# A change to a kernel

A Trainium2 kernel in raw Bass. Each change is traced through the code before it is run; then its result is given, and at the end why.

## The inputs

From the reference program:

~~~python
D_MODEL = 1024
BATCH = 1
SEQ = 512
DEPTH = 1
CTX_LEN = 256
GRID_W = 64
HEAD_DIM = 128
N_Q_HEADS = D_MODEL // HEAD_DIM
N_KV_HEADS = N_Q_HEADS // 4
GQA_GROUP = N_Q_HEADS // N_KV_HEADS
ROPE_AXIS_DIM = HEAD_DIM // 2
ROPE_THETA = 10000.0
Q_BLOCK = 128
CONV_DIM = D_MODEL
CONV_WIDTH = 31
PEER_HEADS = 8
PEER_N_KEYS = 128
PEER_EXPERTS = PEER_N_KEYS * PEER_N_KEYS
PEER_TOPK = 16
PEER_KEY_DIM = 256
PEER_HALF = PEER_KEY_DIM // 2
PEER_CHUNK = 128
N_MOD = 6
EPS = 1e-6
Q_W = N_Q_HEADS * HEAD_DIM
KV_W = N_KV_HEADS * HEAD_DIM
IN_SPLITS = (Q_W, Q_W + KV_W, Q_W + 2 * KV_W, Q_W + 2 * KV_W + 2 * CONV_DIM, Q_W + 2 * KV_W + 2 * CONV_DIM + D_MODEL)
IN_W = IN_SPLITS[-1] + D_MODEL
HEAD_DIM_2 = 64
MOBA_HEADS = D_MODEL // 128
MOBA_WIDTH = MOBA_HEADS * HEAD_DIM_2
DIFF_HEADS = D_MODEL // 256
DIFF_QK_WIDTH = DIFF_HEADS * 2 * HEAD_DIM_2
DIFF_VDIM = 2 * HEAD_DIM_2
DIFF_WIDTH = DIFF_HEADS * DIFF_VDIM
MIX_WIDTH = MOBA_WIDTH + DIFF_WIDTH
MOBA_BLOCK = 256
def setup_inputs(seed=0):
    out = dict(first_inputs(seed))
    for name, value in second_inputs(seed + 1).items():
        if name != "x":
            out[name + "_2"] = value
    return out
def setup_inputs(seed=0):
    import zlib
    import numpy as np
    out = dict(_drawn_inputs(seed))
    spreads = {}
    factors = {'ctx': 4.842,
     'b_mod': 3.986,
     'norm1_g': 3.053,
     'q_norm_g': 8.0,
     'k_norm_g': 8.0,
     'conv_b': 8.0,
     'conv_ln_g': 2.921,
     'conv_ln_b': 8.0,
     'norm_g_2': 4.241,
     'moba_q_norm_2': 8.0,
     'moba_k_norm_2': 8.0,
     'diff_q_norm_2': 7.897,
     'diff_k_norm_2': 8.0,
     'lambda_q1_2': 4.359,
     'lambda_k1_2': 3.419,
     'lambda_q2_2': 3.068,
     'lambda_k2_2': 8.0,
     'diff_subln_2': 24.776}
    for name, (base, spread) in spreads.items():
        noise = np.random.default_rng([zlib.crc32(name.encode()), seed]).standard_normal(out[name].shape)
        drawn = base * np.exp(spread * noise) if base else spread * noise
        out[name] = __import__('jax').numpy.asarray(drawn.astype(out[name].dtype))
    for name, factor in factors.items():
        out[name] = (out[name] * factor).astype(out[name].dtype)
    return out
~~~

## The kernel

This version passes the check below. Parts that the changes do not touch are left out, as marked.

~~~python
from collections import namedtuple
from contextlib import ExitStack
import numpy as np
import concourse.bass as bass
from concourse import mybir
F32 = mybir.dt.float32
F32R = mybir.dt.float32r
U32 = mybir.dt.uint32
ALU = mybir.AluOpType
ACT = mybir.ActivationFunctionType
AX = mybir.AxisListType.X
T = 512
D = 1024
# ... lines 14 to 16 left out
NRAW = 4
NRING = 5
MROW = 512
NG = 32
# ... lines 21 to 29 left out
for _name, _n in (("bmod", 48), ("n1", 8), ("n2", 8), ("convb", 8), ("lng", 8),
                  ("lnb", 8), ("ng2", 8), ("mqg", 1), ("mkg", 1), ("dqg", 1), ("dkg", 1),
                  ("taps", 31 * 8)):
# ... lines 33 to 37 left out
for _name, _n in (("qg", 128), ("kg", 128), ("subln", 128),
                  ("lq1", 64), ("lk1", 64), ("lq2", 64), ("lk2", 64)):
    ROW[_name] = (_at, _n)
# ... lines 41 to 70 stand in the diff
            p += [(w, 4 * g + j) for j in range(4)]
    for g in (0, 1, 2, 4, 5, 6, 3, 7):
        p += mv("w_in2", g)
    return p + mv("w_out2", 0) + mv("w_out2", 1)
PLAN = stream_plan()
CH = {key: n for n, key in enumerate(PLAN)}
RING = {}
for _n, _key in enumerate(PLAN):
# ... lines 79 to 83 left out
for _m in range(NPARK):
    for _n in range(12):
# ... lines 86 to 99 left out
def second_order():
    out = []
    for kind, units, fill, lag in (("m", 32, FILL_MOBA, 4), ("d", 16, FILL_DIFF, 7)):
        at = 0
        for n in range(units + lag):
# ... lines 105 to 112 left out
            if n < units:
                out.append((kind + "A", n))
                steps = 22 if kind == "m" else 12
# ... lines 116 to 121 left out
def psum_plan():
# ... lines 123 to 137 left out
    for n, key in enumerate(EARLY):
# ... lines 139 to 143 left out
        use(("qT", h), 6 + h % 2)
# ... lines 145 to 151 stand in the diff
            for i in range(2):
                use(("s", n + 2, i), 2 * (n % 2) + i)
        if job:
# ... lines 155 to 162 left out
    for cb in range(2, 8):
        use(("ao", cb), cb % 4)
    for w in ("co", "wo"):
        for cb in range(8):
# ... lines 167 to 202 left out
    for step in SECOND:
# ... lines 204 to 209 left out
        elif what in ("mA", "dA"):
# ... lines 211 to 213 left out
        elif what in ("mB", "dB"):
            use(("tp", what[0], n), 2)
        elif what in ("mC", "dC"):
# ... lines 217 to 224 left out
def ring_plan():
# ... lines 226 to 232 left out
    for n, key in enumerate(PLAN):
# ... lines 234 to 250 left out
        elif w in ("w_ao", "w_co", "w_o"):
            last(key, (w[2:] if w != "w_o" else "wo", i))
        elif w == "w_pq":
# ... lines 254 to 260 stand in the diff
USED = ring_plan()
MODS = {n: i + 1 for i, n in enumerate(n for n, key in enumerate(PLAN) if key[0] == "w_mod")}
# ... lines 263 to 265 left out
LOW = {}
_n = {"lo": 0, "lov": 0}
# ... lines 268 to 276 left out
SIGNALS = (
    "vecs", "ident", "iota", "rows", "cos", "sin", "ctx", "x", "crow", "modw0", "modw1", "modw2", "modw3", "modw4", "modw5", "modw6", "modw7",
    "raw0", "raw1", "raw2", "raw3", "pkg0", "pkg1", "pkg2", "sga", "sgc", "x1", "keys", "pk0", "pk1", "pk2",
    "wd0", "wd1", "early_g0", "early_w0", "early_w1",
# ... lines 281 to 287 stand in the diff
    "actg", "pnorm", "sc", "ssq", "kst", "sq", "gb", "pexp", "sgas", "sgcs", "sqc", "cRh", "mRh", "hch", "hxh", "h2h", "h3h",
# ... lines 289 to 291 left out
def build(nc, a, out):
    ctx = ExitStack()
    with ctx:
        s = {n: ctx.enter_context(nc.semaphore("s_" + n)) for n in SIGNALS}
        for i in range(8):
            s[f"full{i}"] = ctx.enter_context(nc.semaphore(f"s_full{i}"))
        full = [s[f"full{i}"] for i in range(8)]
        free = [ctx.enter_context(nc.semaphore(f"s_free{i}")) for i in range(8)]
        bank = [ctx.enter_context(nc.psum_tensor(f"bank{i}", [128, 512], F32)) for i in range(8)]
        def at(name, kb, shape, dt=F32):
            return nc.alloc_sbuf_tensor_at(name, shape, dt, offset=BASE + int(kb * KB))
        FB = 136
        vecs = at("vecs", 0, [128, NVEC])
        mod = at("mod", 1.5, [128, 48, 2])
        ident = at("ident", 2, [128, 128])
        ones = at("ones", 2.5, [128, 128])
# ... lines 308 to 315 left out
        XA, XB = (XAh, XAl), (XBh, XBl)
# ... lines 317 to 325 stand in the diff
        vt = at("vt", FB, [128, 6, 256])
# ... lines 327 to 335 left out
        cst = at("cst", FB + 62, [128, 4, 128])
        snt = at("snt", FB + 64, [128, 4, 128])
# ... lines 338 to 357 left out
        g2r = at("g2r", FB + 28, [128, 1024])
# ... lines 359 to 398 left out
        ssq, rs = sml[:, 0:8], sml[:, 8:16]
        a1, a1c, a2 = sml[:, 32:40], sml[:, 40:48], sml[:, 48:56]
# ... lines 401 to 403 left out
        def vec(name, i=0, n=1):
            o = VEC[name][0] + i
            return vecs[:, o:o + n]
# ... lines 407 to 417 left out
            return (pk if j < 52 else (pk[0], pk[1], pk3))[j % 3]
# ... lines 419 to 437 stand in the diff
                nonlocal made
                while made <= min(upto, len(PLAN) - 1):
                    n = made
                    if n >= NRAW:
                        if n - NRAW in MODS:
                            e.wait_ge(s["wmod"], MODS[n - NRAW])
                        else:
                            low, count = LOW[n - NRAW]
                            e.wait_ge(s[low], count)
                    e.dma_start(raw[:, n % NRAW, :], key_ap(PLAN[n])).then_inc(s[f"raw{n % NRAW}"], 16)
                    made += 1
# ... lines 449 to 455 left out
                e.dma_start(gd[j], pk_buf(j)[:, :]).then_inc(s[f"pk{j % 3}"], 16)
# ... lines 457 to 474 stand in the diff
                    store_gate(GATE_OF[n])
            for v, name, lo in ((sga, "sga", 0), (sgc, "sgc", 8)):
                if lo == 0:
                    for i in range(3):
# ... lines 479 to 485 stand in the diff
            e.wait_ge(s["cRv"], 4)
            e.wait_ge(s["cRg"], 4)
            e.dma_start(keys[:, :, :], a["keys"]).then_inc(s["keys"], 16)
            loads(CH["w_pq", 15] + 4)
# ... lines 490 to 552 left out
        def tensor_program(e):
# ... lines 554 to 558 left out
            def chunk(key):
                n = CH[key]
                low, count = LOW[n]
                e.wait_ge(s[low], count)
# ... lines 563 to 568 left out
            def blocks(name, k):
                if k in LOW_V:
                    e.wait_ge(s[name + "v"], LOW_V.index(k) + 1)
                else:
                    e.wait_ge(s[name + "g"], LOW_G.index(k) + 1)
# ... lines 574 to 582 left out
            def gemm_tok_chunk(key, q, work, X_of, ready=None):
                hi, lo = chunk(key)
                for n, tag in enumerate(work):
                    X, tb = X_of[n]
# ... lines 587 to 609 left out
            def cs_ready():
                e.wait_ge(s["cs"], 2)
            def xs_ready():
                e.wait_ge(s["ident"], 16)
                e.wait_ge(s["xs"], 4)
# ... lines 615 to 626 left out
            for h in range(2):
                for i, n0, nn in ((0, 0, 4), (1, 4, 2)):
                    o, done = hold(("kT", h, i))
                    if h == 0 and i == 0:
                        e.wait_ge(s["kn"], 1)
# ... lines 632 to 635 left out
            for h in range(8):
                o, done = hold(("qT", h))
                if h == 0:
                    e.wait_ge(s["qn"], 4)
# ... lines 640 to 660 left out
            def values1(n):
# ... lines 662 to 668 left out
# ... lines 669 to 675 stand in the diff
                if job:
                    gemm_T(job, XA, ("j", n))
# ... lines 678 to 680 left out
            def merge_att(cb):
# ... lines 682 to 703 stand in the diff
                else:
                    e.wait_ge(s["cRg"], k // 2 + 1)
            for cb in range(8):
                gemm_T(("w_co", cb), XA, ("co", cb), conv_ready if cb == 0 else None)
            def merged_ready(k):
                e.wait_ge(s["mRl"], k + 1)
# ... lines 710 to 747 left out
# ... lines 748 to 754 stand in the diff
                        for k in range(4):
                            t = e.matmul(o[:, k * 128:(k + 1) * 128], ones[:, :], dg[:, 4 * i + k, :],
# ... lines 757 to 798 left out
            for q in range(12):
                steps = parked(52 + q)
# ... lines 801 to 811 left out
            def second(p, j):
                hi, lo = chunk(("v", 4 * V_ORDER[p] + j))
                e.wait_ge(s["prodl"], 4 * p + j + 1)
                first, last = p == 0 and j == 0, p == NG - 1 and j == 3
# ... lines 816 to 931 left out
        def scalar_program(e):
            split = 0
            def ahead(last):
                nonlocal split
                while split <= min(last, len(PLAN) - 1):
                    n = split
                    split += 1
                    if n in MODS:
# ... lines 940 to 947 stand in the diff
                    e.activation(Rh[:, r % NRING, :], raw[:, n % NRAW, :], ACT.Copy).then_inc(s["hi"], 1)
            def root(name, v):
                e.wait_ge(s["var"], ROOTS[name])
                e.activation(v, v, ACT.Sqrt).then_inc(s["std"], 1)
            def high(name, X, off, n, tmp):
                for k in range(8):
                    u = USES[name, k]
                    e.wait_ge(free[u.bank], u.done)
                    e.activation(X[0][:, k, off:off + n], tmp[k % 4][:, 0:n], ACT.Copy).then_inc(s[name + "h"], 1)
# ... lines 957 to 964 stand in the diff
            n_sq = 0
            def square_sums(name, v, o, nb):
                nonlocal n_sq
                e.wait_ge(s[name], 16)
                for b in range(nb):
                    if n_sq:
                        e.wait_ge(s["ssq"], n_sq)
                    e.activation(junk[:, :], v[:, b, :], ACT.Square, accum_out=ssq[:, o + b:o + b + 1]
                                 ).then_inc(s["ssq"], 1)
# ... lines 974 to 983 stand in the diff
# ... lines 984 to 987 left out
            def queries_norm(tb):
                if tb >= 2:
                    e.wait_ge(s["qn"], tb - 1)
# ... lines 991 to 1013 left out
            def glu_gate(cb):
                u = USES[GLU[cb, 0]]
                e.wait_ge(full[u.bank], u.full)
                if cb >= 2:
                    e.wait_ge(s["conv"], cb - 1)
                e.activation(gb[cb % 2][:, 15:527], bank[u.bank][:, :], ACT.Sigmoid).then_inc(free[u.bank], 1)
            def gate(m):
                u = USES[GATES[m]]
                e.wait_ge(full[u.bank], u.full)
                if m == 5:
                    e.wait_ge(s["qn"], 4)
# ... lines 1025 to 1035 left out
            for h in range(2):
                for i, n0, nn in ((0, 0, 4), (1, 4, 2)):
                    u = USES["kT", h, i]
                    e.wait_ge(full[u.bank], u.full)
                    if h == 0 and i == 0:
                        e.wait_ge(s["qn"], 4)
# ... lines 1042 to 1047 left out
            def exps1(n):
# ... lines 1049 to 1053 left out
                e.wait_ge(s["neg"], n + 1)
# ... lines 1055 to 1078 left out
            def normed1(n):
                ks = sml[:, 104 + 8 * (n % 3):112 + 8 * (n % 3)]
                e.wait_ge(s["pinv"], n + 1)
                e.activation(P1[n % 3][:, :], P1[n % 3][:, :], ACT.Copy, scale=ks[:, 7:8]).then_inc(s["pnorm"], 1)
# ... lines 1083 to 1096 stand in the diff
                    gate(GATE_OF[n])
                elif job and job[1] >= 8:
                    glu_gate(job[1] - 8)
                if n >= 1 and (n - 1) % 2 == 1:
                    values1(n - 1)
            values1(31)
# ... lines 1103 to 1115 stand in the diff
                e.wait_ge(s["cn"], cb + 1)
                if cb >= 4:
                    if cb % 2:
                        e.wait_ge(s["cRv"], (cb - 4) // 2 + 1)
                    else:
                        e.wait_ge(s["cRg"], (cb - 4) // 2 + 1)
                e.activation(lt[i][:, :], cout[:, cb, :], ACT.Silu, bias=vec("lnb", cb), scale=vec("lng", cb)
# ... lines 1123 to 1138 stand in the diff
                if b:
# ... lines 1140 to 1144 left out
            def by_token(name, i, dst):
                u = USES[name, i]
                e.wait_ge(full[u.bank], u.full)
                e.activation(dst[:, 512 * i:512 * i + 512], bank[u.bank][:, :], ACT.Copy).then_inc(free[u.bank], 1)
# ... lines 1149 to 1160 stand in the diff
                if j >= 3:
# ... lines 1162 to 1345 left out
        def gpsimd_program(e):
            made = 0
            def lows(last):
                nonlocal made
                while made <= min(last, len(PLAN) - 1):
                    n = made
                    made += 1
                    if n in MODS or n in LOW_DVE:
                        continue
                    r = RING[n]
                    e.wait_ge(s["hi"], r + 1)
                    e.tensor_tensor(Rl[:, r % NRING, :], raw[:, n % NRAW, :], Rh[:, r % NRING, :].bitcast(F32),
                                    ALU.subtract).then_inc(s["lo"], 1)
            def low(name, X, off, n, tmp):
                for k in LOW_G:
                    e.wait_ge(s[name + "h"], k + 1)
                    e.tensor_tensor(X[1][:, k, off:off + n], tmp[k % 4][:, 0:n], X[0][:, k, off:off + n].bitcast(F32),
                                    ALU.subtract).then_inc(s[name + "g"], 1)
            lows(2)
# ... lines 1365 to 1379 stand in the diff
            e.wait_ge(free[6], USES["bp", 3].done)
# ... lines 1381 to 1415 left out
        def vector_program(e):
            n_own = 0
            def own(ins):
                nonlocal n_own
                n_own += 1
                ins.then_inc(s["dve"], 1)
                return n_own
            def after(count):
                e.wait_ge(s["dve"], count)
            def variance(name, dst, src, n):
                e.tensor_scalar(dst, src, 1.0 / n, EPS, ALU.mult, ALU.add).then_inc(s["var"], 1)
            def invert(name, v):
                e.wait_ge(s["std"], ROOTS[name])
                return own(e.reciprocal(v, v))
            def scale_vec(dst, part, stream, g):
# ... lines 1431 to 1443 stand in the diff
                        e.wait_ge(s[name + "h"], k - 3)
                        if k - 4 in LOW_G:
                            e.wait_ge(s[name + "g"], LOW_G.index(k - 4) + 1)
                        else:
                            e.wait_ge(s[name + "v"], LOW_V.index(k - 4) + 1)
                        if name == "h2" and k < 7:
                            e.wait_ge(s["xtb"], k - 3)
                        elif name == "h2":
                            y = USES["xt", 0]
                            e.wait_ge(full[y.bank], y.full)
                    if sft is None:
                        t = e.tensor_scalar(tmp[k % 4][:, 0:n], bank[u.bank][:, 0:n], scl[:, k:k + 1], None, ALU.mult)
                    else:
                        t = e.tensor_scalar(tmp[k % 4][:, 0:n], bank[u.bank][:, 0:n], scl[:, k:k + 1], sft[:, k:k + 1],
                                            ALU.mult, ALU.add)
                    t.then_inc(free[u.bank], 1)
                    if k >= 2:
                        low(k - 2)
                low(6)
                low(7)
            e.memset(ones[:, :], 1.0).then_inc(s["ones"], 1)
            def mod_row(w, i, m):
                return e.tensor_tensor_reduce(out=w, in0=w, in1=crow[:, i, :], scale=1.0, scalar=0.0, op0=ALU.mult,
                                              op1=ALU.add, accum_out=mod[:, m, i:i + 1])
            def dot(w, i, m):
                return e.tensor_tensor_reduce(out=dump[:, :], in0=w, in1=crow[:, i, :], scale=1.0, scalar=0.0,
                                              op0=ALU.mult, op1=ALU.add, accum_out=mod[:, m, i:i + 1])
# ... lines 1471 to 1501 stand in the diff
            after(scale_vec(a1c, 1, 1, "n1"))
            into_T("hc", XB, 0, 256, a1c, mod[:, 0:8, 1], tmps)
            e.wait_ge(s["cos"], 16)
            e.wait_ge(s["sin"], 16)
# ... lines 1506 to 1539 left out
            def keys_norm():
# ... lines 1541 to 1544 left out
                e.wait_ge(s["qn"], 3)
                rope(v4[:, 0:4, :, :], fold["kg"][0][:, :, :], fold["kg"][1][:, :, :]).then_inc(s["kn"], 1)
            def queries_norm(tb):
# ... lines 1548 to 1551 left out
                if tb:
                    e.wait_ge(s["qn"], tb)
                else:
                    after(max(t_fold, t_pad))
                if tb == 3:
                    e.wait_ge(s["kn"], 1)
                rope(q4, c[:, tb:tb + 1, :], sn[:, tb:tb + 1, :]).then_inc(s["qn"], 1)
            def glu_times(cb):
                u, g = USES[GLU[cb, 1]], USES[GLU[cb, 0]]
                gv = gb[cb % 2][:, 15:527]
                e.wait_ge(full[u.bank], u.full)
                e.wait_ge(free[g.bank], g.done)
                e.tensor_tensor(gv, gv, bank[u.bank][:, :], ALU.mult).then_inc(free[u.bank], 1)
            def modulation(m0, m1):
                for m in range(m0, m1):
# ... lines 1567 to 1584 stand in the diff
                e.wait_ge(free[u.bank], u.done)
                if cb == 0:
                    e.wait_ge(free[6], USES["qT", 6].done)
                    e.wait_ge(free[7], USES["qT", 7].done)
                t = own(e.tensor_scalar(o, g[:, 0:512], vec("taps", 31 * cb), vec("convb", cb), ALU.mult, ALU.add))
                for j in range(1, 31):
                    yield
                    after(t)
                    ins = e.scalar_tensor_tensor(out=o, in0=g[:, j:j + 512], scalar=vec("taps", 31 * cb + j), in1=o,
                                                 op0=ALU.mult, op1=ALU.add)
                    if j < 30:
                        t = own(ins)
# ... lines 1597 to 1605 stand in the diff
                e.wait_ge(full[u0.bank], u0.full)
                own(e.tensor_reduce(ks[:, 0:1], bank[u0.bank][:, :], AX, ALU.max))
                tap()
# ... lines 1609 to 1615 left out
                e.tensor_scalar(ks[:, 3:4], ks[:, 2:3], -SC1, None, ALU.mult).then_inc(s["neg"], 1)
            def finish1(n):
# ... lines 1618 to 1624 left out
                e.reciprocal(ks[:, 7:8], ks[:, 6:7]).then_inc(s["pinv"], 1)
                tap()
            def values_low(n):
# ... lines 1628 to 1630 left out
# ... lines 1631 to 1681 stand in the diff
            e.wait_ge(s["std"], ROOTS["conv"])
            e.reciprocal(rsd[:, :], rsd[:, :]).then_inc(free[u.bank], 1)
            e.wait_ge(free[u.bank], u.done)
            e.wait_ge(s["sub"], 8)
            for cb in range(8):
                e.tensor_tensor(cout[:, cb, :], cout[:, cb, :], rsd[:, :], ALU.mult).then_inc(s["cn"], 1)
                if cb % 2:
# ... lines 1689 to 1695 stand in the diff
                e.wait_ge(s["sgcs"], cb + 1)
                e.tensor_tensor(sgc[:, cb, :], sgc[:, cb, :], bank[u.bank][:, :], ALU.mult).then_inc(free[u.bank], 1)
# ... lines 1698 to 1703 stand in the diff
            e.wait_ge(s["cRh"], 8)
            after(t_mod)
            for cb in range(8):
                u = USES["wo", cb]
# ... lines 1708 to 1713 stand in the diff
                        u = USES[name, tb, i]
                        v = x1[:, tb, i * 512:(i + 1) * 512]
                        e.wait_ge(full[u.bank], u.full)
                        e.tensor_tensor(v, v, bank[u.bank][:, :], ALU.add).then_inc(free[u.bank], 1)
            e.wait_ge(s["x1"], 16)
            add_T("x1")
            for b in range(4):
                o = 128 + 2 * b
                e.wait_ge(s["sqd"], b + 1)
# ... lines 1723 to 1730 stand in the diff
# ... lines 1731 to 1918 left out
            e.tensor_tensor(x1[:, 0, :], x1[:, 0, :], yb[:, 0, :], ALU.add).then_inc(s["x2"], 1)
            for tb in range(3):
                for i in range(2):
# ... lines 1922 to 1924 left out
                    e.tensor_tensor(yb[:, tb + 1, h], bank[u.bank][:, :], g2r[:, h], ALU.mult).then_inc(free[u.bank], 1)
# ... lines 1926 to 2006 left out
            for step in SECOND:
# ... lines 2008 to 2059 left out
                elif what == "dD":
                    part = step[2]
# ... lines 2062 to 2089 left out
        def _(e):
            sync_program(e)
        @block.vector
        def _(e):
            vector_program(e)
        @block.scalar
        def _(e):
            scalar_program(e)
        @block.gpsimd
        def _(e):
            gpsimd_program(e)
        @block.tensor
        def _(e):
            tensor_program(e)
def kernel(**inp):
# ... lines 2105 to 2114 left out
    vec = {"bmod": colv(f["b_mod"]), "n1": colv(f["norm1_g"]),
# ... lines 2116 to 2118 left out
    for n, w in (("mqg", "moba_q_norm_2"), ("mkg", "moba_k_norm_2"), ("dqg", "diff_q_norm_2"),
                 ("dkg", "diff_k_norm_2")):
        vec[n] = np.tile(f[w].reshape(64, 1), (2, 1))
# ... lines 2122 to 2127 left out
    cos = np.concatenate([np.cos(ang_r)] * 2 + [np.cos(ang_c)] * 2, 1).astype(np.float32)
    sin = np.concatenate([-np.sin(ang_r), np.sin(ang_r), -np.sin(ang_c), np.sin(ang_c)], 1).astype(np.float32)
# ... lines 2130 to 2165 left out
~~~

## The check

Each version is built for the chip and then run in the instruction-level simulator with its race detector on. The run must end, and the outputs must be finite and agree with the reference within bounds. A version can fail by a data race, a semaphore race, a deadlock, NaN or inf, wrong values, a read of memory that it has not written, or a refusal by the build. The simulator fills memory that was never written with NaN and refuses most reads of bytes that still belong to an earlier tile.

## Change 1, to the kernel above

~~~diff
--- before.py
+++ after.py
@@ -41,30 +41,22 @@
     _at += _n
 NROW = _at
 def attention_jobs():
-    gates = [("w_g", m) for m in range(5, 16)]
-    jobs = [gates[0], None, gates[1], None]
-    for cb in range(2, 8):
-        jobs += [("w_u", 8 + cb), ("w_u", cb), None, gates[cb]]
-    jobs += [gates[8], gates[9], gates[10], None]
-    return list(zip(jobs, [int(n % 8 in (1, 4, 7)) for n in range(32)]))
+    jobs = [None] * 32
+    for cb, n in zip(range(2, 8), (5, 10, 14, 19, 23, 28)):
+        jobs[n], jobs[n + 1] = ("w_u", 8 + cb), ("w_u", cb)
+    for m, n in zip(range(5, 16), (0, 2, 3, 8, 12, 13, 17, 18, 22, 26, 27)):
+        jobs[n] = ("w_g", m)
+    return jobs
 EARLY = [("w_u", 8), ("w_u", 0), ("w_u", 9), ("w_u", 1)] + [("w_g", m) for m in range(5)]
 def stream_plan():
     def mv(w, g):
         return [(w, g, q) for q in range(4)]
-    p = mv("w_qkv", 0) + mv("w_qkv", 1)
-    step = 16
-    for n, key in enumerate(mv("w_qkv", 2) + EARLY):
-        p += [key]
-        if n < 10:
-            p += [("w_mod", step), ("w_mod", step + 1)]
-            step += 2
-    for job in attention_jobs():
-        p += [("w_mod", step + i) for i in range(job[1])]
-        p += [job[0]] if job[0] else []
-        step += job[1]
-    for w in ("w_ao", "w_co", "w_o"):
-        p += [(w, m) for m in range(8)]
-    p += [("w_pq", m) for m in range(16)]
+    p = mv("w_qkv", 0) + mv("w_qkv", 1) + mv("w_qkv", 2) + EARLY
+    p += [job for job in attention_jobs() if job]
+    for i, w in enumerate(("w_ao", "w_co", "w_o", "w_pq")):
+        for m in range(8):
+            p += [(w, m), ("w_mod", 16 + 8 * i + m)]
+    p += [("w_pq", m) for m in range(8, 16)]
     p += [("u", j) for j in range(4 * NPARK)]
     for m in range(NPARK):
         for w, g in (("u", NPARK + m), ("v", m), ("v", NPARK + m)):
@@ -145,7 +137,7 @@
     for n in range(2):
         for i in range(2):
             use(("s", n, i), 2 * (n % 2) + i)
-    for n, (job, steps) in enumerate(attention_jobs()):
+    for n, job in enumerate(attention_jobs()):
         use(("t", n, 0), 4)
         use(("t", n, 1), 5)
         if n + 2 < 32:
@@ -254,7 +246,7 @@
             last(key, ("pq", i))
         elif key in EARLY:
             last(key, ("e", EARLY.index(key)))
-    for n, (job, steps) in enumerate(attention_jobs()):
+    for n, job in enumerate(attention_jobs()):
         if job:
             last(job, ("j", n))
     return out
@@ -281,7 +273,7 @@
     "ga0", "ga1", "ga2", "ga3", "ga4", "ga5", "ga6", "wg0", "wg1", "gt0", "fin_g", "mrow", "out",
     "hi", "lo", "lov", "chunk", "wmod",
     "var", "std",
-    "dve", "ones", "cs", "xs", "neg", "pinv", "m1b", "kn", "qn", "conv", "sub", "cn", "mg", "mRl", "cRv",
+    "dve", "ones", "cs", "xs", "neg", "pinv", "m1b", "m1c", "kn", "qn", "conv", "sub", "cn", "mg", "mRl", "cRv",
     "hcv", "hxv", "h2v", "h3v", "h2s", "top", "weigh", "oh", "prod", "prodl", "h3s", "yb", "xn",
     "neg2", "diag", "eid", "sp", "x2", "pmix", "mixd", "gated", "expin", "lamin",
     "xtb",
@@ -317,9 +309,9 @@
         xs = at("xs", FB + 12, [128, 4, 1024])
         cs = at("cs", FB + 28, [128, 2, 1024])
         junk = at("junk", FB + 58, [128, 1024])
-        dump = at("dump", FB + 67, [128, 1024])
+        dump = at("dump", 100, [128, 1024])
         modw = [at(f"modw{i}", o, [128, 1024]) for i, o in enumerate(
-            [104 + 4 * i for i in range(8)] + [FB + 36 + 4 * i for i in range(5)] + [36, 40, 60])]
+            [104 + 4 * i for i in range(8)] + [FB + 36 + 4 * i for i in range(5)] + [FB + 62, FB + 67, FB + 58])]
         crow = at("crow", 64, [128, 2, 1024])
         tmps = [at(f"tmp{i}", FB + i, [128, 256]) for i in range(4)]
         tmps1 = [at(f"tmp{i}", FB + 2 * i - 4, [128, 512]) for i in range(4, 8)]
@@ -419,19 +411,15 @@
         def pk_stores(j):
             return [(s[f"pk{i}"], 16 * len(range(i, j, 3))) for i in range(3) if j > i]
         jobs = attention_jobs()
-        JOB = {n: CH[job] for n, (job, _) in enumerate(jobs) if job}
-        MS, _m = {}, 36
-        for _n, (_, _steps) in enumerate(jobs):
-            MS[_n] = list(range(_m, _m + _steps))
-            _m += _steps
-        GATES = [("e", 4 + m) for m in range(5)] + [("j", n) for n, (job, _) in enumerate(jobs) if job and job[0] == "w_g"]
-        GATE_OF = {n: int(job[1]) for n, (job, _) in enumerate(jobs) if job and job[0] == "w_g"}
+        JOB = {n: CH[job] for n, job in enumerate(jobs) if job}
+        GATES = [("e", 4 + m) for m in range(5)] + [("j", n) for n, job in enumerate(jobs) if job and job[0] == "w_g"]
+        GATE_OF = {n: int(job[1]) for n, job in enumerate(jobs) if job and job[0] == "w_g"}
         PKG = [m % 2 for m in range(4)] + [0] + [2] * 11
         PKG_N = [PKG[:m + 1].count(PKG[m]) for m in range(16)]
         GLU = {}
         for cb in range(8):
             for part, key in enumerate((("w_u", 8 + cb), ("w_u", cb))):
-                GLU[cb, part] = ("e", EARLY.index(key)) if cb < 2 else ("j", [job for job, _ in jobs].index(key))
+                GLU[cb, part] = ("e", EARLY.index(key)) if cb < 2 else ("j", jobs.index(key))
         def sync_program(e):
             made = 0
             def loads(upto):
@@ -457,18 +445,19 @@
             e.dma_start(vecs[:, :], a["vecs"]).then_inc(s["vecs"], 16)
             e.dma_start(crow[:, 0, :], a["crow"][0].partition_broadcast(128)).then_inc(s["crow"], 16)
             e.dma_start(crow[:, 1, :], a["crow"][1].partition_broadcast(128)).then_inc(s["crow"], 16)
-            for i in range(16):
-                if i == 4:
-                    e.dma_start(xs[:, :, :], a["x"].rearrange("(b p) d -> p b d", p=128)).then_inc(s["x"], 16)
-                e.dma_start(modw[i][:, :], a["w_mod"][(8 + i) % 16]).then_inc(s[f"modw{i // 2}"], 16)
-            e.dma_start(cs[:, :, :], a["ctx"].rearrange("(b p) d -> p b d", p=128)).then_inc(s["ctx"], 16)
+            e.dma_start(xs[:, :, :], a["x"].rearrange("(b p) d -> p b d", p=128)).then_inc(s["x"], 16)
+            for k in range(8):
+                for i in range(2):
+                    if k == 7 and i == 1:
+                        e.wait_ge(s["ssq"], 6)
+                    e.dma_start(modw[2 * k + i][:, :], a["w_mod"][8 * i + k]).then_inc(s[f"modw{k}"], 16)
+                if k == 3:
+                    e.dma_start(cs[:, :, :], a["ctx"].rearrange("(b p) d -> p b d", p=128)).then_inc(s["ctx"], 16)
             for n, key in enumerate(EARLY):
                 loads(CH[key] + 4)
                 if key[0] == "w_g":
                     store_gate(key[1])
             for n in range(32):
-                for m in MS[n]:
-                    loads(CH["w_mod", m] + 4)
                 if n in JOB:
                     loads(JOB[n] + 4)
                 if n in GATE_OF:
@@ -479,7 +468,7 @@
                         e.wait_ge(s[f"pkg{i}"], 16 * PKG.count(i))
                     e.wait_ge(free[7], USES["y", 31].done)
                 e.dma_start(v[:, :, :], gg[lo:lo + 8].rearrange("m p t -> p m t")).then_inc(s[name], 16)
-            loads(CH["w_co", 7] + 4)
+            loads(CH["w_o", 2])
             e.wait_ge(s["mRl"], 8)
             e.dma_start(x1[:, :, :], a["x"].rearrange("(b p) d -> p b d", p=128)).then_inc(s["x1"], 16)
             loads(CH["w_o", 7] + 4)
@@ -669,7 +658,7 @@
                 t.then_inc(done, 1)
             scores1(0)
             scores1(1)
-            for n, (job, steps) in enumerate(jobs):
+            for n, job in enumerate(jobs):
                 turn1(n)
                 if n + 2 < 32:
                     scores1(n + 2)
@@ -682,22 +671,22 @@
                 if cb == 0:
                     e.wait_ge(free[7], USES["y", 31].done)
                 gemm_T(("w_ao", cb), XB, ("ao", cb))
+            for cb in range(4):
+                merge_att(cb)
             o, done = hold(("mu",))
             e.wait_ge(s["ones"], 1)
             for cb in range(8):
                 e.wait_ge(s["conv"], cb + 1)
                 t = e.matmul(o[:, :], ones[:, :], cout[:, cb, :], start=(cb == 0), stop=(cb == 7))
             t.then_inc(done, 1)
-            merge_att(0)
-            merge_att(1)
+            merge_att(4)
+            merge_att(5)
             o, _ = hold(("var",))
             for cb in range(8):
                 e.wait_ge(s["sqc"], cb + 1)
                 e.matmul(o[:, :], ones[:, :], lt[cb % 4][:, :], start=(cb == 0), stop=(cb == 7)).then_inc(s["ltv"], 1)
-            merge_att(2)
-            merge_att(3)
-            for cb in range(4, 8):
-                merge_att(cb)
+            merge_att(6)
+            merge_att(7)
             def conv_ready(k):
                 if k % 2:
                     e.wait_ge(s["cRv"], k // 2 + 1)
@@ -748,7 +737,7 @@
             turned_back(7)
             for m in range(16):
                 gemm_T(("w_pq", m), XA, ("pq", m), (lambda k: blocks("h2", k)) if m == 0 else None)
-                if m == 3:
+                if m == 10:
                     e.wait_ge(s["diag"], 1)
                     for i in range(2):
                         o, done = hold(("g2", i))
@@ -940,8 +929,6 @@
                         continue
                     r = RING[n]
                     e.wait_ge(s[f"raw{n % NRAW}"], 16 * (n // NRAW + 1))
-                    if r in (3, 4):
-                        e.wait_ge(s["m1b"], 1)
                     if r >= NRING:
                         read, count = USED[BY_RING[r - NRING]]
                         e.wait_ge(s[read], count)
@@ -957,8 +944,6 @@
             e.dma_start(ident[:, :], a["ident"]).then_inc(s["ident"], 16)
             e.dma_start(iota[:, :], a["iota"].partition_broadcast(128)).then_inc(s["iota"], 16)
             e.dma_start(rows[:, :], a["rows"].partition_broadcast(128)).then_inc(s["rows"], 16)
-            e.dma_start(cst[:, :, :], a["cos"].rearrange("(b p) d -> p b d", p=128)).then_inc(s["cos"], 16)
-            e.dma_start(snt[:, :, :], a["sin"].rearrange("(b p) d -> p b d", p=128)).then_inc(s["sin"], 16)
             e.wait_ge(s["crow"], 32)
             for i in range(2):
                 e.activation(crow[:, i, :], crow[:, i, :], ACT.Silu).then_inc(s["sc"], 1)
@@ -974,10 +959,13 @@
                     n_sq += 1
             square_sums("x", xs, 0, 4)
             root("x", rs[:, 0:4])
-            ahead(2)
+            square_sums("ctx", cs, 4, 2)
+            ahead(1)
             high("hx", XA, 0, 512, tmps1)
-            square_sums("ctx", cs, 4, 2)
             root("ctx", rs[:, 4:6])
+            e.wait_ge(s["m1c"], 1)
+            e.dma_start(cst[:, :, :], a["cos"].rearrange("(b p) d -> p b d", p=128)).then_inc(s["cos"], 16)
+            e.dma_start(snt[:, :, :], a["sin"].rearrange("(b p) d -> p b d", p=128)).then_inc(s["sin"], 16)
             def queries(g):
                 ahead(CH["w_qkv", g, 3] + 3)
                 for tb in range(4):
@@ -1083,14 +1071,12 @@
             exps1(0)
             exps1(1)
             normed1(0)
-            for n, (job, steps) in enumerate(jobs):
+            for n, job in enumerate(jobs):
                 turned1(n)
                 if n + 1 < 32:
                     normed1(n + 1)
                 if n + 2 < 32:
                     exps1(n + 2)
-                for m in MS[n]:
-                    ahead(CH["w_mod", m] + 3)
                 if job:
                     ahead(JOB[n] + 3)
                 if n in GATE_OF:
@@ -1103,13 +1089,15 @@
             e.wait_ge(s["sga"], 16)
             for m in range(8):
                 e.activation(sga[:, m, :], sga[:, m, :], ACT.Sigmoid).then_inc(s["sgas"], 1)
-            ahead(CH["w_ao", 1] + 3)
+            ahead(CH["w_ao", 1] + 4)
+            for cb in range(2, 5):
+                ahead(CH["w_ao", cb] + 4)
             for cb in range(8):
                 e.wait_ge(s["sub"], cb + 1)
                 if cb >= 4:
                     e.wait_ge(s["ltv"], cb - 3)
                 e.activation(lt[cb % 4][:, :], cout[:, cb, :], ACT.Square).then_inc(s["sqc"], 1)
-            ahead(CH["w_ao", 3] + 3)
+            ahead(CH["w_ao", 7])
             root("conv", rsd[:, :])
             for cb in range(8):
                 i = cb % 4
@@ -1123,16 +1111,17 @@
                              ).then_inc(s["sil"], 1)
                 e.wait_ge(s["sil"], cb + 1)
                 e.activation(XAh[:, cb, :], lt[i][:, :], ACT.Copy).then_inc(s["cRh"], 1)
-                if cb % 2:
-                    ahead(CH["w_ao", 4 + cb // 2] + 3)
+                if cb == 3:
+                    ahead(CH["w_co", 0])
+            ahead(CH["w_co", 1])
             e.wait_ge(s["sgc"], 16)
             for m in range(8):
                 e.activation(sgc[:, m, :], sgc[:, m, :], ACT.Sigmoid).then_inc(s["sgcs"], 1)
             for cb in range(8):
-                ahead(CH["w_co", cb] + 3)
+                ahead(CH["w_co", cb] + 4)
                 e.wait_ge(s["mg"], cb + 1)
                 e.activation(XBh[:, cb, :], sgc[:, cb, :], ACT.Copy).then_inc(s["mRh"], 1)
-            ahead(CH["w_o", 7] + 3)
+            ahead(CH["w_o", 7] + 4)
             for b in range(4):
                 u = USES["x1", b, 1]
                 e.wait_ge(free[u.bank], u.done)
@@ -1149,12 +1138,12 @@
             by_token("xt", 0, x0)
             by_token("xt", 1, x0)
             for m in range(16):
-                ahead(CH["w_pq", m] + 3)
+                ahead(CH["w_pq", m] + 4)
                 u = USES["pq", m]
                 e.wait_ge(full[u.bank], u.full)
                 e.activation(qp[:, m, :], bank[u.bank][:, :], ACT.Copy).then_inc(free[u.bank], 1)
-                if m in (4, 5):
-                    by_token("g2", m - 4, g2r)
+                if m in (11, 12):
+                    by_token("g2", m - 11, g2r)
             def parked(j):
                 u = USES["pk", j]
                 e.wait_ge(full[u.bank], u.full)
@@ -1365,15 +1354,15 @@
             low("hx", XA, 0, 512, tmps1)
             lows(CH["w_qkv", 1, 1] + 2)
             low("hc", XB, 0, 256, tmps)
-            lows(CH["w_ao", 3] + 3)
+            lows(CH["w_ao", 7])
             for cb in range(8):
                 if cb % 2 == 0:
                     e.wait_ge(s["cRh"], cb + 1)
                     e.tensor_tensor(XAl[:, cb, :], lt[cb % 4][:, :], XAh[:, cb, :].bitcast(F32), ALU.subtract
                                     ).then_inc(s["cRg"], 1)
-                else:
-                    lows(CH["w_ao", 4 + cb // 2] + 3)
-            lows(CH["w_o", 7] + 3)
+                elif cb == 3:
+                    lows(CH["w_co", 0])
+            lows(CH["w_o", 7] + 4)
             low("h2", XA, 0, 512, lu)
             lows(CH["u", 51] + 3)
             e.wait_ge(s["iota"], 16)
@@ -1431,13 +1420,15 @@
                 t = own(e.tensor_scalar(dst, mod[:, 8 * part:8 * part + 8, stream], 1.0, None, ALU.add))
                 after(t)
                 return own(e.tensor_tensor(dst, dst, vec(g, 0, 8), ALU.mult))
-            def into_T(name, X, off, n, scl, sft, tmp):
+            def into_T(name, X, off, n, scl, sft, tmp, first=None):
                 def low(k):
                     if k in LOW_V:
                         e.wait_ge(s[name + "h"], k + 1)
                         e.tensor_tensor(X[1][:, k, off:off + n], tmp[k % 4][:, 0:n],
                                         X[0][:, k, off:off + n].bitcast(F32), ALU.subtract).then_inc(s[name + "v"], 1)
                 for k in range(8):
+                    if first:
+                        first(k)
                     u = USES[name, k]
                     e.wait_ge(full[u.bank], u.full)
                     if k >= 4:
@@ -1471,31 +1462,40 @@
             def mod_bias(m0, m1, i, t):
                 after(t)
                 return own(e.tensor_tensor(mod[:, m0:m1, i], mod[:, m0:m1, i], vec("bmod", m0, m1 - m0), ALU.add))
+            e.wait_ge(s["ssq"], 4)
+            variance("x", rs[:, 0:4], ssq[:, 0:4], D)
+            after(invert("x", rs[:, 0:4]))
+            for b in range(4):
+                e.tensor_scalar(xs[:, b, :], xs[:, b, :], rs[:, b:b + 1], None, ALU.mult).then_inc(s["xs"], 1)
             e.wait_ge(s["sc"], 2)
-            for i in range(16):
-                e.wait_ge(s[f"modw{i // 2}"], 32)
-                after(n_own)
-                t = own(dot(modw[i][:, :], 0, (8 + i) % 16))
-                if i == 7:
-                    e.wait_ge(s["ssq"], 4)
-                    variance("x", rs[:, 0:4], ssq[:, 0:4], D)
-                    after(invert("x", rs[:, 0:4]))
-                    for b in range(4):
-                        e.tensor_scalar(xs[:, b, :], xs[:, b, :], rs[:, b:b + 1], None, ALU.mult).then_inc(s["xs"], 1)
             e.wait_ge(s["vecs"], 16)
-            after(mod_bias(0, 16, 0, t))
-            after(scale_vec(a1, 1, 0, "n1"))
-            into_T("hx", XA, 0, 512, a1, mod[:, 0:8, 0], tmps1)
+            def first_mods(k):
+                e.wait_ge(s[f"modw{k}"], 32)
+                for i in range(2):
+                    after(n_own)
+                    t = own(dot(modw[2 * k + i][:, :], 0, 8 * i + k))
+                m2 = mod[:, k:16:8, 0]
+                after(t)
+                t = own(e.tensor_tensor(m2, m2, vec("bmod", k, 9)[:, 0:9:8], ALU.add))
+                after(t)
+                t = own(e.scalar_tensor_tensor(out=a1[:, k:k + 1], in0=mod[:, 8 + k, 0:1], scalar=1.0, in1=vec("n1", k),
+                                               op0=ALU.add, op1=ALU.mult))
+                after(t)
+            into_T("hx", XA, 0, 512, a1, mod[:, 0:8, 0], tmps1, first_mods)
             for i in (13, 14, 15) + tuple(range(13)):
-                t = mod_row(modw[i][:, :], 1, (8 + i) % 16)
-                if i == 15:
+                t = mod_row(modw[i][:, :], 1, 8 * (i % 2) + i // 2)
+                if i == 13:
+                    t.then_inc(s["m1c"], 1)
+                elif i == 12:
                     t.then_inc(s["m1b"], 1)
                 else:
                     t = own(t)
+                    t_m1 = t
             e.wait_ge(s["ssq"], 6)
             variance("ctx", rs[:, 4:6], ssq[:, 4:6], D)
+            e.wait_ge(s["m1c"], 1)
             e.wait_ge(s["m1b"], 1)
-            t = mod_bias(0, 16, 1, t)
+            t = mod_bias(0, 16, 1, t_m1)
             after(max(t, invert("ctx", rs[:, 4:6])))
             for b in range(2):
                 e.tensor_scalar(cs[:, b, :], cs[:, b, :], rs[:, 4 + b:5 + b], None, ALU.mult).then_inc(s["cs"], 1)
@@ -1567,18 +1567,13 @@
                     n = CH["w_mod", m]
                     e.wait_ge(s[f"raw{n % NRAW}"], 16 * (n // NRAW + 1))
                     mod_row(raw[:, n % NRAW, :], 0, m).then_inc(s["wmod"], 1)
-            modulation(16, 20)
             queries_norm(0)
-            modulation(20, 24)
             queries_norm(1)
             queries_norm(2)
-            modulation(24, 28)
             keys_norm()
             glu_times(0)
-            modulation(28, 32)
             queries_norm(3)
             glu_times(1)
-            modulation(32, 36)
             def conv(cb):
                 g, o = gb[cb % 2], cout[:, cb, :]
                 u = USES[GLU[cb, 1]]
@@ -1597,9 +1592,15 @@
                     else:
                         ins.then_inc(s["conv"], 1)
                 yield
-            taps = iter(())
+            def all_taps():
+                for cb in range(8):
+                    yield from conv(cb)
+            taps = all_taps()
+            n_taps = 0
             def tap():
-                next(taps, None)
+                nonlocal n_taps
+                if next(taps, True) is None:
+                    n_taps += 1
             def scores1(n):
                 ks = sml[:, 104 + 8 * (n % 3):112 + 8 * (n % 3)]
                 u0, u1 = USES["s", n, 0], USES["s", n, 1]
@@ -1631,51 +1632,47 @@
                 e.tensor_tensor(XBl[sl], bank[u.bank][:, 0:256], XBh[sl].bitcast(F32), ALU.subtract
                                 ).then_inc(free[u.bank], 1)
             def put_off(n):
-                if n in JOB and jobs[n][0][0] == "w_u" and jobs[n][0][1] < 8:
-                    glu_times(jobs[n][0][1])
+                if n in JOB and jobs[n][0] == "w_u" and jobs[n][1] < 8:
+                    glu_times(jobs[n][1])
                 if n >= 1 and (n - 1) % 2 == 1:
                     values_low(n - 1)
             scores1(0)
             scores1(1)
             finish1(0)
             for n in range(32):
-                if n % 4 == 0:
-                    for _ in taps:
-                        pass
-                    taps = conv(n // 4)
                 if n:
                     put_off(n - 1)
                 if n + 1 < 32:
                     finish1(n + 1)
                 if n + 2 < 32:
                     scores1(n + 2)
-                if MS[n]:
-                    modulation(MS[n][0], MS[n][-1] + 1)
-                tap()
-                tap()
-                tap()
+                while n_taps < 7 * 31 * (n + 1) // 32:
+                    tap()
             put_off(31)
             values_low(31)
-            for _ in taps:
-                pass
-            e.wait_ge(s["wmod"], 32)
-            t_mod = mod_bias(16, 48, 0, n_own)
             def merge_att(cb):
                 u = USES["ao", cb]
                 e.wait_ge(full[u.bank], u.full)
                 e.wait_ge(s["sgas"], cb + 1)
                 e.tensor_tensor(sga[:, cb, :], sga[:, cb, :], bank[u.bank][:, :], ALU.mult).then_inc(free[u.bank], 1)
+            for cb in range(3):
+                modulation(16 + 2 * cb, 18 + 2 * cb)
+                merge_att(cb)
+                while n_taps < 7 * 31 + (11, 21, 31)[cb]:
+                    tap()
             u = USES["mu",]
             e.wait_ge(full[u.bank], u.full)
             e.tensor_scalar(mu[:, :], bank[u.bank][:, :], 1.0 / D, None, ALU.mult).then_inc(free[u.bank], 1)
-            merge_att(0)
-            merge_att(1)
             e.wait_ge(free[u.bank], u.done)
             e.wait_ge(s["conv"], 8)
             for cb in range(8):
                 e.tensor_tensor(cout[:, cb, :], cout[:, cb, :], mu[:, :], ALU.subtract).then_inc(s["sub"], 1)
-            merge_att(2)
             merge_att(3)
+            modulation(22, 24)
+            e.wait_ge(s["wmod"], 8)
+            t_mod = mod_bias(16, 24, 0, n_own)
+            merge_att(4)
+            merge_att(5)
             u = USES["var",]
             e.wait_ge(s["ltv"], 8)
             variance("conv", rsd[:, :], bank[u.bank][:, :], D)
@@ -1689,7 +1686,8 @@
                     e.wait_ge(s["cRh"], cb + 1)
                     e.tensor_tensor(XAl[:, cb, :], lt[cb % 4][:, :], XAh[:, cb, :].bitcast(F32), ALU.subtract
                                     ).then_inc(s["cRv"], 1)
-                    merge_att(4 + cb // 2)
+                    if cb in (3, 7):
+                        merge_att(6 + cb // 4)
             for cb in range(8):
                 u, y = USES["co", cb], USES["ao", cb]
                 e.wait_ge(full[u.bank], u.full)
@@ -1698,6 +1696,7 @@
                 e.wait_ge(free[y.bank], y.done)
                 e.wait_ge(free[u.bank], u.done)
                 e.tensor_tensor(sgc[:, cb, :], sgc[:, cb, :], sga[:, cb, :], ALU.add).then_inc(s["mg"], 1)
+                modulation(24 + cb, 25 + cb)
                 e.wait_ge(s["mRh"], cb + 1)
                 e.tensor_tensor(XBl[:, cb, :], sgc[:, cb, :], XBh[:, cb, :].bitcast(F32), ALU.subtract
                                 ).then_inc(s["mRl"], 1)
@@ -1708,6 +1707,9 @@
                 e.wait_ge(full[u.bank], u.full)
                 e.tensor_scalar(cout[:, cb, :], bank[u.bank][:, :], mod[:, 16 + cb, 0:1], None, ALU.mult
                                 ).then_inc(free[u.bank], 1)
+                modulation(32 + cb, 33 + cb)
+            e.wait_ge(s["wmod"], 24)
+            t_mod = mod_bias(24, 40, 0, n_own)
             def add_T(name):
                 for tb in range(4):
                     for i in range(2):
@@ -1723,8 +1725,12 @@
                 variance(f"h2{b}", sml[:, o + 1:o + 2], sml[:, o:o + 1], D)
                 after(invert(f"h2{b}", sml[:, o + 1:o + 2]))
                 e.tensor_scalar(h2[:, b, :], x1[:, b, :], sml[:, o + 1:o + 2], None, ALU.mult).then_inc(s["h2s"], 1)
+            after(t_mod)
             after(scale_vec(a2, 4, 0, "n2"))
             into_T("h2", XA, 0, 512, a2, mod[:, 24:32, 0], lu)
+            modulation(40, 48)
+            e.wait_ge(s["wmod"], 32)
+            after(mod_bias(40, 48, 0, n_own))
             e.wait_ge(s["ident"], 16)
             for k in range(8):
                 t = e.tensor_scalar(dg[:, k, :], ident[:, :], mod[:, 40 + k, 0:1], None, ALU.mult)
~~~

### Trace

1. The diff, in its order.
- `attention_jobs` returns plain jobs. `stream_plan` moves the `w_mod` chunks 16..47 out of the early and attention phases into `w_ao`, `w_co`, `w_o` and `w_pq`.
- `psum_plan` and `ring_plan` only unpack jobs differently. Signal `m1c` is new.
- `dump` moves from FB+67 to 100. `modw[13..15]` move from 36, 40, 60 to FB+62, FB+67, FB+58.
- `JOB`, `GATES`, `GATE_OF` and `GLU` are adapted, and `MS` is dropped.
- Sync: x is loaded first, `modw` comes in pairs (k, 8+k), a wait on `ssq` 6 stands before `modw[15]`, and the `loads` bounds change.
- Tensor: `merge_att` order, and g2 after m == 10.
- Scalar: the `m1b` wait for ring 3, 4 goes, cos/sin loads move behind `m1c`, the ctx squares move before hx, `ahead(2)` becomes `ahead(1)`, and later bounds change.
- GpSimd: later `lows` bounds change. The first call, `lows(2)`, is not in the diff.
- Vector: `first_mods(k)` runs inside `into_T("hx")`, the `mod_row` mapping changes, and the taps schedule, modulation placement and bias groups change.

2. New addresses, with FB = 136. `modw[8..12]` take 172..192 KB, `modw[15]` 194..198, `modw[13]` 198..202 and `modw[14]` 203..207. `junk` is at 194..198, so does loading `modw[15]` overwrite a square still being written? Sync has `e.wait_ge(s["ssq"], 6)` at k == 7, i == 1, and the six squares (4 of x, 2 of ctx) are the only early users of `junk` printed. That closes. `cst` at 198..200 and `snt` at 200..202 lie under `modw[13]`. Their loads now follow `e.wait_ge(s["m1c"], 1)`, and `m1c` is raised by the `mod_row` of i == 13, its last reader. That closes too. The highest end, 207 KB, equals the end of the old `dump`.

3. Ring slots. The old `modw` at 36, 40 and 60 was guarded by `if r in (3, 4): e.wait_ge(s["m1b"], 1)`. No `modw` stands below 104 now, so the removed wait goes with the removed overlap.

4. Does the new `modw` order match the names? Sync writes `modw[2k+i]` from `a["w_mod"][8*i+k]`, the dots use row `8 * i + k`, and the later rows use `8 * (i % 2) + i // 2`. For i = 13 this is 8+6 = 14, loaded as k = 6, i = 1, row 14. The bias slice `vec("bmod", k, 9)[:, 0:9:8]` gives columns k and k+8, matching `mod[:, k:16:8, 0]`: two elements each. The waits on `dve` stand between each write and its reader.

5. Does sync's `ssq` 6 wait close a cycle? Scalar squares x (4), waits `var` for x, then squares ctx (2). Vector raises `var` for x at its start, after `ssq` 4. The ctx load is issued at k == 3, before the wait. No cycle.

6. Scalar and GpSimd start-up. In the new scalar program:
`root("x", rs[:, 0:4])`, `square_sums("ctx", cs, 4, 2)`, `ahead(1)`, `high("hx", XA, 0, 512, tmps1)`.
`ahead(1)` loops while `split <= 1`, for n = 0 and 1. Both are `w_qkv` chunks with RING 0 and 1, and each increments `hi` once, so `hi` stands at 2.
GpSimd begins with `lows(2)`: n = 0, 1, 2. For n = 2, r = 2, it issues `e.wait_ge(s["hi"], r + 1)`, which is `hi >= 3`. PLAN[2] is ("w_qkv", 0, 2), not in MODS. It would be skipped only if 2 were in `LOW_DVE`, whose definition is left out. In the old code `ahead(2)` gave exactly 3.

7. Who raises `hi` to 3? Only `ahead` increments `hi` in the printed lines. The next `ahead` is in `queries(g)`, after `high("hx")`, `root("ctx")` and the `m1c` wait. So GpSimd stays in `lows(2)` until scalar leaves `high("hx")`.

8. Can scalar leave `high("hx")`? For each k it waits `free[u.bank]` at `u.done`, raised by vector's scaling in `into_T`. Trips k = 0..3 need only the transposes and `first_mods(k)`, so `hxh` reaches 4. At k = 4 vector waits `hxh >= 1`, then, if 0 is in `LOW_G`, `hxg >= LOW_G.index(0) + 1`. For k = 5, 6, 7 the same question is asked of blocks 1, 2, 3. `hxg` is raised only by GpSimd's `low("hx", ...)`, which follows `lows(2)` in its program.
With any of blocks 0..3 in `LOW_G`, vector waits on GpSimd, GpSimd waits on `hi` 3 from scalar, and scalar waits on vector's next `free`. The cycle closes at k = 4..7. The lists are left out, but leaving GpSimd none of the first four blocks would be odd for a split between two engines.

9. Could `LOW_DVE` save chunk 2? Then vector would have to make its low part and raise `lov`. The printed vector lines from the start through `into_T("hc")` hold no such instruction. The old pairing of `ahead(2)` with `lows(2)` also fits a chunk that GpSimd handles. The cycle remains the reading that the printed lines support.

10. `dump` at 100..104. `dot` writes it in `first_mods(7)`, while `hx` blocks up to 6 are going into XA. The XA addresses are left out. If XAl ended at 104, a GpSimd low of block 6 could meet the dots of k = 7. That would be a race, at k = 7, but it rests on unseen addresses and comes later than a stop at k = 4.

11. Later counts. PLAN's mods run 16, 17, ..., 47 in ascending order. Modulation runs 16..23 before `wmod` 8, then 24..39 before `wmod` 24, then 40..47 before `wmod` 32. Those counts agree. `t_mod` for 16..23 covers the `mod[:, 16 + cb]` read in "wo", and g2's `diag` follows the last bias. `lows(CH["w_ao", 7])` pairs with `ahead(CH["w_ao", 7])`, and `lows(CH["w_co", 0])` at cb == 3 pairs with scalar's. Only the first pair, `ahead(1)` with `lows(2)`, is out of step.

12. Taps. Each `conv` yields 31 times, so 8*31 = 248 in all. The attention loop runs to 217, and the merge loop adds 11, 21, 31 to reach 248. The last `conv` increment comes with the last tap, before the `mu` read. This closes.

13. Weighing: the start-up cycle is met first and does not depend on timing: GpSimd needs `hi` 3, scalar gives 2 before `high("hx")`, and vector needs GpSimd's `hxg`. The `dump` overlap is possible and later. The remaining doubt is the unseen `LOW_DVE` and `LOW_G`. The forecast is a deadlock.

Verdict before the run: it deadlocks (chance of passing: 23 in 100).

### Result

The version deadlocked.

~~~text
DeadlockException: Deadlock detected!
simulate(): machine quiescent with 58 timeline(s) still parked — deadlock:
  core 0 I-11083: parked on SemWait { wait: SyncWait { sync_type: semaphore, id: 149, ant_name: Some("s_hi"), wait_mode: sem_ge_imm, wait_value: Some(3), wait_reg: None }, receive_overhead_ns: 35 }
  core 0 I-12918: parked on SemWait { wait: SyncWait { sync_type: semaphore, id: 222, ant_name: Some("s_hxg"), wait_mode: sem_ge_imm, wait_value: Some(1), wait_reg: None }, receive_overhead_ns: 29 }
[cut]
~~~

## Trying a fix

Steps 6 to 8 found this fault: `s_hi` parked at 3 is `lows(2)` at n = 2, and `s_hxg` parked at 1 waits on that GpSimd program. The message is cut. `ahead(2)` supplies the third `hi` before `high("hx")`, restoring the pair and keeping the early context squares.

~~~diff
--- before.py
+++ after.py
@@ -961,5 +961,5 @@
             root("x", rs[:, 0:4])
             square_sums("ctx", cs, 4, 2)
-            ahead(1)
+            ahead(2)
             high("hx", XA, 0, 512, tmps1)
             root("ctx", rs[:, 4:6])
~~~

Three `hi` increments let `lows(2)` end, so GpSimd reaches `low("hx", ...)` and raises `hxg`. Chunk 2 needs no freed raw slot or ring slot, and the sixth `ssq` stands before the call, so sync's wait cannot block its load. No count or address changes. The main risk is a fault hidden until now: `dump` at 100 to 104 KB may lie on the last low blocks of XA, whose addresses are left out, while `first_mods(7)` writes it. Chance of passing: 73 in 100.

The patched version passed the check.

The pass confirms that three `hi` increments before `high("hx")` break the cycle. The patch cures the fault. It gives up one part of the change, as that pass again stands behind the split of chunk 2. Shortening GpSimd's `lows(2)` to `lows(1)` is another place to mend. The forecast's risk about `dump` rested on left-out XA addresses, and the run shows no such race; the patched version was not run on a chip.

## Why change 1 failed

The deciding rule comes from the code: a wait must be met by an increment that is not itself behind that wait. Before the change, the three increments of `ahead(2)` stood in front of `high("hx")` and met the last wait of `lows(2)`, so GpSimd reached its hx blocks without help from that pass. A chip would hang too (not run); the Trainium skill's page on debugging hangs lists unsatisfiable semaphore waits as a cause.

The trace in hindsight. The forecast was right, by the true cause. Steps 6 to 8 decided it.

The result settles the doubt of steps 6 and 9: chunk 2 is GpSimd's, since a wait for `hi` 3 was parked. It also bears out step 8's guess that `LOW_G` holds a block in 0..3.

Step 10's possible race on `dump` at 100 rested on left-out XA addresses. The patched version keeps `dump` there and its run shows no race. Step 3 also rested on unprinted ring addresses.

To carry over. When an engine's early work is shortened or moved, such as `ahead(2)` to `ahead(1)`, recount the semaphore against its partner's unchanged first waits, then check whether the next increment lies behind a loop that needs that partner.
